# A change to a kernel

A Trainium2 kernel in Tile. Each change is traced through the code before it is run; then its result is given, and at the end why.

## The inputs

From the reference program:

~~~python
D_MODEL = 1024
BATCH = 1
SEQ = 1024
DEPTH = 1
DEC_BATCH = 8
DEC_SEQ = 4
PAST_LEN = 8192
PAGE_SIZE = 128
D_MIX = 2 * D_MODEL
POOL_WIDTH = D_MIX // 4
POOL_WINDOWS = (2, 4, 8, 16)
POOL_GROUPS = len(POOL_WINDOWS)
POOL_GDIM = POOL_WIDTH // POOL_GROUPS
POOL_BUF = max(POOL_WINDOWS) - 1
SSD_WIDTH = D_MIX // 2
SSD_HEAD_DIM = 64
SSD_HEADS = SSD_WIDTH // SSD_HEAD_DIM
SSD_GROUPS = 2
SSD_HPG = SSD_HEADS // SSD_GROUPS
SSD_STATE = 128
SSD_CHUNK = 128
SSD_GN = SSD_GROUPS * SSD_STATE
SSD_CONV_DIM = SSD_WIDTH + 2 * SSD_GN
CONV_WIDTH = 4
LRU_WIDTH = D_MIX // 4
LRU_HEADS = 8
LRU_HDIM = LRU_WIDTH // LRU_HEADS
LRU_C = 8.0
N_MEM = 256
MEM_HEADS = 4
MEM_HDIM = D_MODEL // MEM_HEADS
D_FF = -(-8 * D_MODEL // (3 * 256)) * 256
EPS = 1e-6
OFF_POOL = 0
OFF_Z = OFF_POOL + POOL_WIDTH
OFF_XBC = OFF_Z + SSD_WIDTH
OFF_DT = OFF_XBC + SSD_CONV_DIM
OFF_GATE = OFF_DT + SSD_HEADS
OFF_LRU = OFF_GATE + LRU_WIDTH
N_IN = OFF_LRU + LRU_WIDTH
F32 = jnp.float32
~~~

The reference program's inputs, by name, type and shape:

~~~text
x_prompt: float32 [1, 1024, 1024]
x_sample: float32 [8, 4, 1024]
mem_prompt: float32 [1, 256, 1024]
state_pool: float32 [1, 8, 15, 512]
state_ssd_conv: float32 [1, 8, 3, 1536]
state_ssd: float32 [1, 8, 16, 64, 128]
state_lru_conv: float32 [1, 8, 3, 512]
state_lru: float32 [1, 8, 512]
cache_mem_k: float32 [1, 8, 256, 4, 256]
cache_mem_v: float32 [1, 8, 256, 4, 256]
norm_mix: float32 [1, 1024]
w_in: float32 [1, 1024, 4112]
pool_w: float32 [1, 4, 128, 128]
pool_scale: float32 [1, 512]
ssd_conv_w: float32 [1, 4, 1536]
ssd_conv_b: float32 [1, 1536]
ssd_dt_bias: float32 [1, 16]
ssd_a_log: float32 [1, 16]
ssd_d: float32 [1, 16]
ssd_norm: float32 [1, 1024]
lru_conv_w: float32 [1, 4, 512]
lru_conv_b: float32 [1, 512]
lru_wa: float32 [1, 8, 64, 64]
lru_ba: float32 [1, 8, 64]
lru_wx: float32 [1, 8, 64, 64]
lru_bx: float32 [1, 8, 64]
lru_lambda: float32 [1, 512]
w_out: float32 [1, 2048, 1024]
norm_mem: float32 [1, 1024]
w_mem_q: float32 [1, 1024, 1024]
w_mem_k: float32 [1, 1024, 1024]
w_mem_v: float32 [1, 1024, 1024]
w_mem_o: float32 [1, 1024, 1024]
norm_ffn: float32 [1, 1024]
w_ffn_gate: float32 [1, 1024, 2816]
w_ffn_up: float32 [1, 1024, 2816]
w_ffn_down: float32 [1, 2816, 1024]
norm_final: float32 [1024]
~~~

## The kernel

This version passes the check below. Parts that the changes do not touch are left out, as marked.

~~~python
import heapq
import itertools
from contextlib import ExitStack
import concourse.bass as bass
import concourse.tile as tile
from concourse import mybir
from concourse._compat import with_exitstack
F32 = mybir.dt.float32
F32R = mybir.dt.float32r
AF = mybir.ActivationFunctionType
OP = mybir.AluOpType
PSUM = bass.MemoryType.PSUM
P = 128
SEQ, NB, NS = 1024, 8, 4
ST = NB * NS
T = SEQ + ST
CW = 352
NCH = 3
LASTP = SEQ - 2 * CW
DM = 1024
KD = DM // P
FF = 2816
FT = FF // P
FGROUPS = ((0, 6), (6, 6), (12, 6), (18, 4))
POOL_WINDOWS = (2, 4, 8, 16)
EPS = 1e-6
NCK = SEQ // P
CY = 15 + CW
def _offsets():
    widths = dict(conv=16 * 5, pscale=4, gmix=8, gmem=8, gffn=8, gfin=8, gssd=8, dskip=8, alog=16, dtb=16,
                  lba=4, lbx=4, lam=4, lh0=32, sconv=288, lconv=96, icnt=64)
    out, at = {}, 0
    for k, w in widths.items():
        out[k] = (at, at + w)
        at += w
    return out, at
COFF, NCONST = _offsets()
MOFF = dict(tri=(0, 128), ident=(128, 256), tris=(256, 352), blk=(352, 448), bsel=(448, 456))
NMASK = 456
# ... lines 40 to 43 left out
NSMALL = _at
@with_exitstack
def hybrid_step(ctx, tc, xT, memT, consts_d, masks_d, wbd_d, poolw_d, spool_d, w_kv, w_xbc, w_dt, w_lg, w_pool, w_z, h0_d,
                w_out1, w_out2, w_q, kc_d, vc_d, w_o, w_gu, w_down,
                yT, ktT, vN, smallo, pssd, sssd):
    nc = tc.nc
    ctx.enter_context(tc.manual_schedule(engines={mybir.EngineType.PE}))
    cp = ctx.enter_context(tc.tile_pool(name="cp", bufs=1))
    wp = ctx.enter_context(tc.tile_pool(name="wp", bufs=2))
    sl = ctx.enter_context(tc.tile_pool(name="sl", bufs=28))
    ps = ctx.enter_context(tc.tile_pool(name="ps", bufs=4, space=PSUM))
    dr = ctx.enter_context(tc.tile_pool(name="dr", bufs=1, space=bass.MemoryType.DRAM))
    cnt = [0]
    def nm(s):
        cnt[0] += 1
        return f"{s}{cnt[0]}"
    def slot(dt=F32, name="s"):
        return sl.tile([P, T], dt, tag="slot", name=nm(name))
    now, queue = [0], []
    def spawn(gen):
        step(gen)
    def step(gen):
        n = next(gen, None)
        if n is not None:
            heapq.heappush(queue, (now[0] + n, next(order), gen))
    def tick():
        now[0] += 1
        while queue and queue[0][0] <= now[0]:
            step(heapq.heappop(queue)[2])
    def drain():
        while queue:
            tick()
    order = itertools.count()
    def mmps():
        return ps.tile([P, CW], F32, tag="mm", name=nm("mm"), bufs=4)
    def smps(shape=(P, 512), name="sm"):
        return ps.tile(list(shape), F32, tag="sm", name=nm(name), bufs=4)
    def load_split(src, n):
        hi = wp.tile([P, n], F32R, tag="whi", name=nm("whi"), bufs=2, padded_shape=[P, 1024])
        lo = wp.tile([P, n], F32R, tag="wlo", name=nm("wlo"), bufs=2, padded_shape=[P, 1024])
        split_into(src, n, hi, lo)
        return hi, lo
    def split_into(src, n, hi, lo):
        for a in range(0, n, 512):
            b = min(a + 512, n)
            raw = wp.tile([P, b - a], F32, tag="wraw", name=nm("wraw"), bufs=3, padded_shape=[P, 512])
            nc.sync.dma_start(raw, src[:, a:b])
            nc.scalar.activation(hi[:, a:b], raw, AF.Copy)
            nc.vector.tensor_tensor(lo[:, a:b], raw, hi[:, a:b].bitcast(F32), op=OP.subtract)
    def load_split_whole(src):
        raw = slot(name="kvw")[:, :DM]
        nc.sync.dma_start(raw, src)
        hi = wp.tile([P, DM], F32R, tag="whi", name=nm("whi"), bufs=2)
        lo = wp.tile([P, DM], F32R, tag="wlo", name=nm("wlo"), bufs=2)
        nc.scalar.activation(hi, raw, AF.Copy)
        nc.vector.tensor_tensor(lo, raw, hi.bitcast(F32), op=OP.subtract)
        return hi, lo
    def strips():
        lists = [(w_xbc[m], DM) for m in (8, 10, 0, 1, 2, 3, 9, 11, 4, 5, 6, 7)]
        lists += [(w_pool[g], DM) for g in range(4)]
        lists += [(w_lg[4 * j + t], DM) for t in range(4) for j in range(2)]
        lists += [(w_z[m], DM) for m in range(8)]
        lists += [(w_out2[m], DM) for m in range(8)] + [(w_out1[m], DM) for m in range(8)]
        lists += [(w_q[m], DM) for m in range(8)]
        lists += [(w_o[g, m], 512) for g in range(2) for m in range(8)]
        for f0, nf in FGROUPS:
            lists += [(w_gu[j, f], DM) for f in range(f0, f0 + nf) for j in range(2)]
            if f0 + nf < FT:
                lists += [(w_down[m, :, f0 * P:(f0 + nf) * P], nf * P) for m in range(8)]
        ahead = None
        for s, n in lists:
            w, ahead = ahead, load_split(s, n)
            if w is not None:
                yield w
        yield ahead
    weights = strips()
    def unit(out, w, xs, cols, kk):
        whi, wlo = w
        for k in range(kk):
            a, b = k * P, k * P + P
            xh, xl = xs[k]
            nc.tensor.matmul(out, whi[:, a:b], xh[:, cols], start=k == 0, stop=False)
            nc.tensor.matmul(out, whi[:, a:b], xl[:, cols], start=False, stop=False)
            nc.tensor.matmul(out, wlo[:, a:b], xh[:, cols], start=False, stop=k == kk - 1)
            if k == kk // 2 - 1:
                tick()
        tick()
    def ch(c):
        return slice(c * CW, (c + 1) * CW)
    cst = cp.tile([P, NCONST], F32, name="cst")
    msk = cp.tile([P, NMASK], F32, name="msk")
    ones = cp.tile([P, P], F32, name="ones")
    nc.vector.memset(ones, 1.0)
    def cc(name, i=None, n=1):
        a, b = COFF[name]
        return cst[:, a:b] if i is None else cst[:, a + i:a + i + n]
    def mk(name):
        a, b = MOFF[name]
        return msk[:, a:b]
    ident = mk("ident")
    tri = mk("tri")
    tris = mk("tris")[:ST]
    sp = ctx.enter_context(tc.tile_pool(name="sp", bufs=2))
    ready = [True] * NCH
    def rstd(c, acc, rbc, n0=0, n1=2):
        ready[c] = False
        yield n0
        pv = smps(name="pv")
        w = (P, P, CW - 2 * P)
        for t in range(3):
            nc.tensor.matmul(pv[:w[t], t:t + 1], acc[:, t * P:t * P + w[t]], ones[:, :1], start=True, stop=True)
        v = sp.tile([P, 3], F32, tag="nv", name=nm("nv"))
        r = sp.tile([P, 3], F32, tag="nr", name=nm("nr"))
        q = sp.tile([P, 3], F32, tag="nq", name=nm("nq"))
        nc.gpsimd.memset(v, 1.0)
        nc.vector.tensor_scalar(v[:, :2], pv[:, :2], 1.0 / DM, EPS, op0=OP.mult, op1=OP.add)
        nc.vector.tensor_scalar(v[:w[2], 2:], pv[:w[2], 2:3], 1.0 / DM, EPS, op0=OP.mult, op1=OP.add)
        nc.scalar.activation(q, v, AF.Sqrt)
        nc.vector.reciprocal(r, q)
        nc.vector.tensor_tensor(q, r, r, op=OP.mult)
        nc.vector.tensor_tensor(q, q, v, op=OP.mult)
        nc.vector.tensor_scalar(q, q, -0.5, 1.5, op0=OP.mult, op1=OP.add)
        nc.vector.tensor_tensor(r, r, q, op=OP.mult)
        yield n1
        pb = smps(name="pb")
        for t in range(3):
            nc.tensor.transpose(pb[:, t * P:t * P + w[t]], r[:w[t], t:t + 1].to_broadcast([w[t], P]), ident[:w[t], :w[t]])
        nc.scalar.activation(rbc[:, ch(c)], pb[:, :CW], AF.Copy)
        ready[c] = True
    def scaled(c, fn):
        while not ready[c]:
            yield 1
        fn()
    def square_into(acc, src, first, tmp):
        if first:
            nc.scalar.activation(acc, src, AF.Square)
        else:
            nc.scalar.activation(tmp, src, AF.Square)
            nc.gpsimd.tensor_tensor(acc, acc, tmp, op=OP.add)
    def upair(hi, lo, src, gname, m, cols):
        nc.scalar.activation(hi[:, cols], src, AF.Copy, scale=cc(gname, m))
        nc.vector.scalar_tensor_tensor(lo[:, cols], src, cc(gname, m), hi[:, cols].bitcast(F32), op0=OP.mult, op1=OP.subtract)
    kv_dram = dr.tile([P, KD * 256], F32, name="kv_dram")
    v_dram = dr.tile([P, 2 * DM], F32, name="v_dram")
    ya_dram = dr.tile([P, 8, T], F32, name="ya_dram")
    h_dram = dr.tile([P, 8, T], F32, name="h_dram")
    mx_ = ExitStack()
    tp = mx_.enter_context(tc.tile_pool(name="tp", bufs=2))
    sd = mx_.enter_context(tc.tile_pool(name="sd", bufs=1))
    outs = sd.tile([P, NSMALL], F32, name="outs")
    def so(name):
        a, b = SOFF[name]
        return outs[:, a:b]
    nc.sync.dma_start(msk, masks_d)
    mhi = [slot(F32R, "mhi")[:, :DM].rearrange("p (k m) -> p k m", k=4) for _ in range(2)]
    mlo = [slot(F32R, "mlo")[:, :DM].rearrange("p (k m) -> p k m", k=4) for _ in range(2)]
    for j in range(2):
        mr = slot(name="mraw")[:, :DM].rearrange("p (k m) -> p k m", k=4)
        for k in range(4):
            nc.sync.dma_start(mr[:, k, :], memT[(4 * j + k) * P:(4 * j + k + 1) * P, :])
        nc.scalar.activation(mhi[j], mr, AF.Copy)
        nc.vector.tensor_tensor(mlo[j], mr, mhi[j].bitcast(F32), op=OP.subtract)
    mpairs = [(mhi[k // 4][:, k % 4, :], mlo[k // 4][:, k % 4, :]) for k in range(KD)]
    u = []
    rb0 = slot(name="rbc")
    acc = slot(name="acc")
    xs = []
    def load_x(k):
        x = slot(name="x")
        nc.sync.dma_start(x, xT[k * P:(k + 1) * P, :])
        if k == 0:
            nc.sync.dma_start(cst, consts_d)
        square_into(acc, x, k == 0, slot(name="sq") if k else None)
        xs.append(x)
    kvw = [load_split_whole(w_kv[0])]
    for m in range(8):
        kvw.append(load_split_whole(w_kv[m + 1]))
        load_x(m)
        pk = ps.tile([P, 256], F32, tag="mm", name=nm("pk"), bufs=4)
        unit(pk, kvw[m], mpairs, slice(0, 256), KD)
        kt = tp.tile([P, 256], F32, tag="cy", name=nm("kt"), bufs=5, padded_shape=[P, CY])
        nc.scalar.activation(kt, pk, AF.Copy)
        nc.scalar.dma_start(kv_dram[:, m * 256:(m + 1) * 256], kt)
        nc.scalar.dma_start(ktT[m * P:(m + 1) * P, :], kt)
    pv = [ps.tile([P, 512], F32, tag="mm", name=nm("pvv"), bufs=4) for _ in range(4)]
    for k in range(KD):
        if k < KD - 1:
            kvw.append(load_split_whole(w_kv[9 + k]))
        whi, wlo = kvw[8 + k]
        if k == 3:
            for c in range(NCH):
                spawn(rstd(c, acc[:, ch(c)], rb0, 1, 2))
        for i in range(2):
            for j in range(2):
                a, e = slice(i * P, (i + 1) * P), slice(j * 512, (j + 1) * 512)
                hi, lo = mpairs[k]
                nc.tensor.matmul(pv[2 * i + j], hi[:, a], whi[:, e], start=k == 0, stop=False)
                nc.tensor.matmul(pv[2 * i + j], lo[:, a], whi[:, e], start=False, stop=False)
                nc.tensor.matmul(pv[2 * i + j], hi[:, a], wlo[:, e], start=False, stop=k == KD - 1)
        tick()
    drain()
    for k in range(KD):
        hi, lo = slot(F32R, "uh"), slot(F32R, "ul")
        nc.vector.scalar_tensor_tensor(xs[k], xs[k], cc("gmix", k), rb0, op0=OP.mult, op1=OP.mult)
        nc.scalar.activation(hi, xs[k], AF.Copy)
        (nc.gpsimd if k % 2 else nc.vector).tensor_tensor(lo, xs[k], hi.bitcast(F32), op=OP.subtract)
        u.append((hi, lo))
    for i in range(2):
        for j in range(2):
            vn = sd.tile([P, 512], F32, tag="seg", name=nm("vn"), bufs=3)
            if j:
                nc.scalar.activation(vn, pv[2 * i + j], AF.Copy)
            else:
                nc.vector.tensor_copy(vn, pv[2 * i + j])
            nc.scalar.dma_start(v_dram[:, i * DM + j * 512:i * DM + j * 512 + 512], vn)
            nc.scalar.dma_start(vN[i * P:(i + 1) * P, j * 512:j * 512 + 512], vn)
    def softplus(p, x, n):
        tt = lambda tag: tp.tile([P, n], F32, tag=tag, name=nm("sp"), bufs=1, padded_shape=[P, CY])
# ... lines 262 to 275 left out
    wdt = tp.tile([P, KD * 16], F32, tag="cy", name="wdt", bufs=5, padded_shape=[P, CY])
    nc.sync.dma_start(wdt, w_dt)
    wdt3 = wdt.rearrange("p (k n) -> p k n", k=KD)
    dtT = slot(name="dtT")
    dpad = slot(F32R, name="dpad")[:, :DM]
    dpad3 = dpad.rearrange("p (k n) -> p k n", k=KD)
    nc.gpsimd.memset(dpad.bitcast(F32), 0.0)
    nc.scalar.activation(dpad3[:, :, :16], wdt3, AF.Copy)
    nc.vector.tensor_tensor(dpad3[:, :, 32:48], wdt3, dpad3[:, :, :16].bitcast(F32), op=OP.subtract)
    dA = sd.tile([P, 144], F32, name="dA")
    dAh = sd.tile([P, 128], F32R, name="dAh")
    dAl = sd.tile([P, 128], F32R, name="dAl")
    trir = sd.tile([P, P], F32R, name="trir")
    nc.gpsimd.tensor_copy(trir, tri)
    acs = sd.tile([P, 144], F32, name="acs")
    dst = sd.tile([P, 144], F32, name="dst")
    eacs = sd.tile([P, 144], F32, name="eacs")
    cd = sd.tile([P, 256], F32, name="cd")
    dt = sd.tile([P, 144], F32, name="dt")
    m4 = sd.tile([P, 4], F32, name="m4")
    hb = sd.tile([P, 8], F32, name="hb")
# ... lines 297 to 303 left out
    def time_steps():
        dts = tp.tile([48, 96], F32, tag="cy", name="dts", bufs=5, padded_shape=[P, CY])
# ... lines 306 to 311 left out
        dtx = tp.tile([P, 144], F32, tag="cy", name="dtx", bufs=5, padded_shape=[P, CY])
# ... lines 313 to 319 left out
        aneg = sd.tile([P, 16], F32, name="aneg")
# ... lines 321 to 326 left out
        dAb = tp.tile([ST, NB, 16], F32, tag="cy", name="dAb", bufs=5, padded_shape=[P, 23, 16])
# ... lines 328 to 330 left out
        spl = sd.tile([P, 4], F32, name="spl")
# ... lines 332 to 356 left out
    def conv_unit(c, psum, conv_i, sstate, pout, sout, prev, y):
        raw = tp.tile([P, 3 + CW], F32, tag="raw", name=nm("raw"), bufs=3)
# ... lines 359 to 368 left out
        if c == 2:
            rs = tp.tile([P, NB, 7], F32, tag="rs", name=nm("rs"), bufs=2)
# ... lines 371 to 378 left out
    def xbc_proj(tiles):
        for m in tiles:
# ... lines 381 to 383 left out
            for c in range(NCH):
                p = mmps()
                unit(p, w, u, ch(c), KD)
                y = tp.tile([P, CW], F32, tag="cy", name=nm("cy"), bufs=5, padded_shape=[P, CY])
# ... lines 388 to 393 left out
    def ssd_prompt(g):
        Bt, Ct = xbc[8 + g], xbc[10 + g]
        hs = sd.tile([P, 512], F32, tag=f"h{g}", name=nm("h"), bufs=1)
# ... lines 397 to 400 left out
        def first(c):
            segs = []
            for q in range(2):
# ... lines 404 to 410 left out
                seg = sd.tile([P, 4, P], F32, tag="seg", name=nm("seg"), bufs=3)
# ... lines 412 to 420 left out
            cbm = sd.tile([P, P], F32, tag="cbm", name=nm("cbm"), bufs=2)
            nc.vector.tensor_tensor(cbm, pcb[:, :P], tri, op=OP.mult)
            btok = sd.tile([P, P], F32, tag="btok", name=nm("btok"), bufs=2)
# ... lines 424 to 427 left out
            xdt = sd.tile([P, 512], F32, tag="xdt", name=nm("xdt"), bufs=2)
            nc.vector.tensor_tensor(r8(xdt), r8(px), bc8(dt, c), op=OP.mult)
            xdd = sd.tile([P, 512], F32, tag="xdd", name=nm("xdd"), bufs=1)
# ... lines 431 to 434 left out
        def second(c, segs, xdt, xdd, btok):
            yt = sd.tile([P, 512], F32, tag="yt", name=nm("yt"), bufs=1)
            if c:
                po = smps(name="po")
# ... lines 439 to 441 left out
            pst = smps(name="pst")
# ... lines 443 to 456 left out
        def third(c, yt):
            py = smps(name="py")
            for j in range(4):
                nc.tensor.transpose(py[:, j * P:(j + 1) * P], yt[:, j * P:(j + 1) * P], ident)
            for j in range(4):
                m = 4 * g + j
                nc.vector.scalar_tensor_tensor(xbc[m][:, tk(c)], xbc[m][:, tk(c)], cc("dskip", m), py[:, j * P:(j + 1) * P],
                                               op0=OP.mult, op1=OP.add)
# ... lines 465 to 476 left out
    def ssd_sample(g):
# ... lines 478 to 480 left out
        cs = sd.tile([P, ST], F32, tag="cs", name=nm("cs"), bufs=1)
        nc.gpsimd.tensor_copy(cs, Ct[:, tk])
        rep3 = lambda t: t[:, None, tk].to_broadcast([P, 3, ST])
        ex = sd.tile([ST, 8, 64], F32, tag="hx", name=nm("ex"), bufs=1, padded_shape=[P, 8, 64])
        nc.vector.tensor_copy(ex, eacs[:ST, hsl][:, :, None].to_broadcast([ST, 8, 64]))
        r3 = [tp.tile([P, 96], F32, tag="r3", name=nm("r3"), bufs=5) for _ in range(5)]
# ... lines 487 to 494 left out
        ebc = sd.tile([P, 4, ST], F32, tag="ebc", name=nm("ebc"), bufs=1)
# ... lines 496 to 498 left out
        cbm = sd.tile([ST, ST], F32, tag="cbms", name=nm("cbms"), bufs=1)
        nc.vector.tensor_tensor(cbm, pcb[:ST, :ST], tris[:, :ST], op=OP.mult)
        nc.tensor.transpose(pcb[:96, P:2 * P], r3[4], ident)
        b3 = sd.tile([96, P], F32R, tag="b3", name=nm("b3"), bufs=1)
# ... lines 503 to 508 left out
        xdt = sd.tile([96, 512], F32, tag=f"h{g}", name=nm("xdts"), bufs=1, padded_shape=[P, 512])
        nc.vector.tensor_tensor(r8(xdt), r8(px[:96]), bcs(dt), op=OP.mult)
        xdd = sd.tile([96, 512], F32, tag="hx", name=nm("xdds"), bufs=1, padded_shape=[P, 512])
        nc.gpsimd.tensor_tensor(r8(xdd), r8(xdt), bcs(dst), op=OP.mult)
        x3 = sd.tile([96, 512], F32R, tag="x3", name=nm("x3"), bufs=1)
# ... lines 514 to 520 left out
        seg = sd.tile([ST, 8, ST], F32, tag="segs", name=nm("segs"), bufs=1)
# ... lines 522 to 527 left out
        ysm = sd.tile([P, 4, ST], F32, tag="ysm", name=nm("ysm"), bufs=1)
# ... lines 529 to 533 left out
        yof = sd.tile([P, 4, ST], F32, tag="yof", name=nm("yof"), bufs=1)
        for b in range(NB):
            h0 = sd.tile([P, 512], F32, tag="hx" if b % 2 else f"h{g}", name=nm("h0"), bufs=1)
            nc.sync.dma_start(h0, h0_d[b, :, g * 512:(g + 1) * 512])
            bm = sd.tile([96, P], F32R, tag="bm", name=nm("bm"), bufs=2)
# ... lines 539 to 556 left out
    def ssd():
        yield from ssd_prompt(0)
        spawn(ssd_sample(0))
        yield from ssd_prompt(1)
        yield from ssd_sample(1)
    def lru_unit(t, c, p, raw, wbd, a, s, xgs):
        xc = tp.tile([P, CW], F32, tag="cy", name=nm("xc"), bufs=5, padded_shape=[P, CY])
# ... lines 564 to 566 left out
        pr = smps((P, CW), name="pr")
# ... lines 568 to 570 left out
        lt = lambda n: tp.tile([P, CW], F32, tag="l" + n, name=nm("l" + n), bufs=1, padded_shape=[P, CY])
        tr, ti, th = lt("r"), lt("i"), lt("h")
        ac, sc = a[:, ch(c)], s[:, ch(c)]
        nc.scalar.activation(tr, pr, AF.Tanh, scale=0.5, bias=hb[:, t:t + 1])
# ... lines 575 to 579 left out
        xg = tp.tile([P, CW], F32, tag="px", name=nm("xg"), bufs=3, padded_shape=[P, CY])
# ... lines 581 to 591 left out
        tv = tp.tile([P, NB], F32, tag="tv", name=nm("tv"), bufs=2)
# ... lines 593 to 598 left out
    def gate_unit(t, c, p, s):
        gt = tp.tile([P, CW], F32, tag="cy", name=nm("gt"), bufs=5, padded_shape=[P, CY])
        nc.scalar.activation(gt, p, AF.Gelu_apprx_tanh)
        yield 4
        nc.vector.tensor_tensor(gt, s[:, ch(c)], gt, op=OP.mult)
        nc.scalar.dma_start(ya_dram[:, 4 + t, ch(c)], gt)
    def lru():
        for t in range(4):
            wbd = sd.tile([P, 2, P], F32, tag="wbd", name=nm("wbd"), bufs=2)
# ... lines 608 to 620 left out
    H = 15
    def pool_unit(g, win, c, p, raws, pw):
        n = CW if c < 2 else LASTP
        raw = tp.tile([P, H + CW], F32, tag="px", name=nm("praw"), bufs=3)
# ... lines 625 to 630 left out
        if c == 2:
            rs = tp.tile([P, NB, H + NS], F32, tag="prs", name=nm("prs"), bufs=1)
# ... lines 633 to 636 left out
        pl = tp.tile([P, CW], F32, tag="cy", name=nm("pl"), bufs=5, padded_shape=[P, CY])
        s, L, d, i, lo = raw, H + n, 1, 0, 0
        while d < win:
            o = tp.tile([P, H + CW], F32, tag=("li", "lh")[i], name=nm("pws"), bufs=1)
# ... lines 641 to 644 left out
        if c == 0:
            e = tp.tile([P, 16], F32, tag="pe", name=nm("pe"), bufs=1)
            nc.vector.tensor_tensor(e, s[:, H:H + 16], cc("icnt", g * 16, 16), op=OP.mult)
            nc.vector.tensor_tensor(pl[:, :16], e, raw[:, H:H + 16], op=OP.subtract)
        if c == 2:
            s, d, i, lo = rs, 1, 0, 0
            while d < win:
                o = tp.tile([P, NB, H + NS], F32, tag=f"psb{i}", name=nm("psb"), bufs=1)
# ... lines 653 to 659 left out
        ya = tp.tile([P, CW], F32, tag="lr", name=nm("ya"), bufs=1, padded_shape=[P, CY])
        nc.scalar.activation(ya, pp, AF.Copy, scale=cc("pscale", g))
        nc.scalar.dma_start(ya_dram[:, g, ch(c)], ya)
    def pool():
        for g, win in enumerate(POOL_WINDOWS):
            pw = sd.tile([P, P], F32, tag="wbd", name=nm("pw"), bufs=2, padded_shape=[P, 2 * P])
            nc.sync.dma_start(pw, poolw_d[:, g])
            w = next(weights)
            raws = []
            for c in range(NCH):
                p = mmps()
                unit(p, w, u, ch(c), KD)
                spawn(pool_unit(g, win, c, p, raws, pw))
    z_pairs = []
    z_acc = []
    def z_proj(ms):
        for m in ms:
            if m == 0:
                z_acc.extend(sd.tile([P, CW], F32, tag="seg", name=nm("zacc"), bufs=3, padded_shape=[P, 512]) for _ in range(NCH))
# ... lines 679 to 681 left out
            for c in range(NCH):
                p = mmps()
                unit(p, w, u, ch(c), KD)
                zt = tp.tile([P, CW], F32, tag="cy", name=nm("zt"), bufs=5, padded_shape=[P, CY])
# ... lines 686 to 688 left out
                sq = tp.tile([P, CW], F32, tag="cy", name=nm("sq"), bufs=5, padded_shape=[P, CY]) if m else None
# ... lines 690 to 701 left out
    for m in range(3, 8):
        z_pairs.append((slot(F32R, "zh"), slot(F32R, "zl")))
    for c in range(NCH):
        for m in range(3, 8):
            upair(*z_pairs[m], xbc[m][:, ch(c)], "gssd", m, ch(c))
    mx_.close()
    rp = ctx.enter_context(tc.tile_pool(name="rp", bufs=1))
    rbc = rp.tile([P, T], F32, name="rbc")
    bp_ = ExitStack()
    bp = bp_.enter_context(tc.tile_pool(name="bp", bufs=1))
    h = [bp.tile([P, T], F32, tag="h", name=nm("h"), bufs=8) for _ in range(8)]
    for m in range(8):
        nc.sync.dma_start(h[m], xT[m * P:(m + 1) * P, :])
    for c in range(NCH):
        spawn(rstd(c, z_acc[c], rbc, 1, 2))
    ypairs = []
    def reload():
        for i in range(8):
            t = bp.tile([P, T], F32, tag="yr", name=nm("yr"), bufs=2)
            nc.sync.dma_start(t, ya_dram[:, i, :])
            hi, lo = slot(F32R, "yh"), slot(F32R, "yl")
            nc.scalar.activation(hi, t, AF.Copy)
            nc.vector.tensor_tensor(lo, t, hi.bitcast(F32), op=OP.subtract)
            ypairs.append((hi, lo))
            yield 5
    spawn(reload())
    for m in range(8):
        w = next(weights)
        for c in range(NCH):
            p = mmps()
            unit(p, w, z_pairs, ch(c), 8)
            def evac(m=m, c=c, p=p):
                t = bp.tile([P, CW], F32, tag="ev", name=nm("ev"), bufs=3)
                nc.vector.tensor_tensor(t, p, rbc[:, ch(c)], op=OP.mult)
                nc.gpsimd.tensor_tensor(h[m][:, ch(c)], h[m][:, ch(c)], t, op=OP.add)
            spawn(scaled(c, evac))
    drain()
    u = [(slot(F32R, "uh"), slot(F32R, "ul")) for _ in range(8)]
    def residual(m, c, p, acc, first, gname, tmp, last=True):
        hc = h[m][:, ch(c)]
        nc.vector.tensor_tensor(hc, hc, p, op=OP.add)
        if last:
            square_into(acc, hc, first, tmp)
            if gname:
                upair(*u[m], hc, gname, m, ch(c))
    acc = [rp.tile([P, CW], F32, tag=f"acc{c}", name=nm("acc"), bufs=1) for c in range(NCH)]
    for m in range(8):
        w = next(weights)
        for c in range(NCH):
            p = mmps()
            unit(p, w, ypairs, ch(c), 8)
            tmp = bp.tile([P, CW], F32, tag="ev", name=nm("ev"), bufs=3)
            residual(m, c, p, acc[c], m == 0, "gmem", tmp)
            if m == 7:
                spawn(rstd(c, acc[c], rbc, 2, 2))
        nc.scalar.dma_start(h_dram[:, m, :], h[m])
    bp_.close()
    s2 = ctx.enter_context(tc.tile_pool(name="s2", bufs=1))
    slot2 = lambda dt, name: s2.tile([P, T], dt, tag="slot2", name=nm(name), bufs=6)
    with ExitStack() as at:
        ap = at.enter_context(tc.tile_pool(name="ap", bufs=1))
        kts = [slot2(F32, "kt")[:, :DM].rearrange("p (k m) -> p k m", k=4) for _ in range(2)]
        vts = [slot2(F32, "vt")[:, :DM] for _ in range(2)]
        for i in range(2):
            nc.sync.dma_start(kts[i], kv_dram[:, i * DM:(i + 1) * DM].rearrange("p (k m) -> p k m", k=4))
            nc.sync.dma_start(vts[i], v_dram[:, i * DM:(i + 1) * DM])
        o = [None] * 8
        qq = [None] * 8
        def softmax(src, rows, out):
            mx = sp.tile([P, 1], F32, tag="mx", name=nm("mx"), bufs=4)
            sm = sp.tile([P, 1], F32, tag="smx", name=nm("smx"), bufs=4)
            nc.vector.tensor_reduce(mx[:rows], src, axis=mybir.AxisListType.X, op=OP.max)
            nc.vector.tensor_scalar(mx[:rows], mx[:rows], -1.0 / 16, None, op0=OP.mult)
            nc.scalar.activation(out, src, AF.Exp, scale=1.0 / 16, bias=mx[:rows], accum_out=sm[:rows])
            nc.vector.reciprocal(sm[:rows], sm[:rows])
            nc.vector.tensor_scalar(out, out, sm[:rows], None, op0=OP.mult)
        def q_proj(ms):
            for m in ms:
                qq[m] = slot(name="q")
                w = next(weights)
                for c in range(NCH):
                    p = mmps()
                    unit(p, w, u, ch(c), KD)
                    spawn(scaled(c, lambda m=m, c=c, p=p: nc.vector.tensor_tensor(qq[m][:, ch(c)], p, rbc[:, ch(c)], op=OP.mult)))
        def sample_head(hd):
            q = qq[2 * hd:2 * hd + 2]
            pst = smps(name="pst_")
            for bb in range(4):
                kb = ap.tile([P, 2, 2, 256], F32, tag="kvb", name=nm("kb"), bufs=4)
                nc.sync.dma_start(kb, kc_d[hd, bb])
                for j in range(2):
                    b = 2 * bb + j
                    for i in range(2):
                        for k in range(2):
                            nc.tensor.matmul(pst[:, i * ST + b * NS:i * ST + (b + 1) * NS], kb[:, j, k, i * P:(i + 1) * P],
                                             q[k][:, SEQ + b * NS:SEQ + (b + 1) * NS], start=k == 0, stop=k == 1)
            st = ap.tile([P, 2, ST], F32, tag="st", name=nm("st"), bufs=2)
            nc.vector.tensor_copy(st, pst[:, :2 * ST].rearrange("p (i r) -> p i r", i=2))
            yield 2
            pz = smps(name="pz")
            for i in range(2):
                nc.tensor.transpose(pz[:ST, i * P:(i + 1) * P], st[:, i, :], ident)
            pr = ap.tile([P, 256], F32, tag="prob", name=nm("probs"), bufs=4)
            softmax(pz[:ST, :256], ST, pr[:ST])
            yield 3
            pz2 = smps(name="pz2")
            for i in range(2):
                nc.tensor.transpose(pz2[:, i * ST:(i + 1) * ST], pr[:ST, i * P:(i + 1) * P], ident[:ST, :ST])
            st = ap.tile([P, 2, ST], F32, tag="st", name=nm("st"), bufs=2)
            nc.vector.tensor_copy(st, pz2[:, :2 * ST].rearrange("p (i r) -> p i r", i=2))
            yield 2
            po = smps(name="pos")
            for bb in range(4):
                vb = ap.tile([P, 2, 2, 256], F32, tag="kvb", name=nm("vb"), bufs=4)
                nc.sync.dma_start(vb, vc_d[hd, bb])
                for j in range(2):
                    b = 2 * bb + j
                    for jj in range(2):
                        for i in range(2):
                            nc.tensor.matmul(po[:, jj * ST + b * NS:jj * ST + (b + 1) * NS], vb[:, j, i, jj * P:(jj + 1) * P],
                                             st[:, i, b * NS:(b + 1) * NS], start=i == 0, stop=i == 1)
            for jj in range(2):
                nc.scalar.activation(o[2 * hd + jj][:, SEQ:], po[:, jj * ST:(jj + 1) * ST], AF.Copy)
        def head(hd):
            q = qq[2 * hd:2 * hd + 2]
            for m in (2 * hd, 2 * hd + 1):
                o[m] = slot(name="o")
            spawn(sample_head(hd))
            prs, ptts = {}, {}
            for lt in range(14):
                if lt < 8:
                    cols = slice(lt * P, (lt + 1) * P)
                    pss = smps((P, 256), name="pss")
                    for k in range(2):
                        m = 2 * hd + k
                        nc.tensor.matmul(pss, q[k][:, cols], kts[m // 4][:, m % 4, :], start=k == 0, stop=k == 1)
                    prs[lt] = ap.tile([P, 256], F32, tag="prob", name=nm("prob"), bufs=4)
                    softmax(pss, P, prs[lt])
                if 2 <= lt < 10:
                    i = lt - 2
                    if i % 4 == 0:
                        ptts[i // 4] = ap.tile([P, 2, 512], F32, tag="ptt", name=nm("ptt"), bufs=2)
                    ppt = smps((P, 256), name="ppt")
                    for j in range(2):
                        nc.tensor.transpose(ppt[:, j * P:(j + 1) * P], prs[i][:, j * P:(j + 1) * P], ident)
                    nc.scalar.activation(ptts[i // 4][:, :, i % 4 * P:(i % 4 + 1) * P], ppt.rearrange("p (i l) -> p i l", i=2), AF.Copy)
                if lt in (7, 8, 11, 12):
                    half, j = (0, lt - 7) if lt < 10 else (1, lt - 11)
                    poa = smps(name="poa")
                    for i in range(2):
                        a = hd * 256 + j * P
                        nc.tensor.matmul(poa, vts[i][:, a:a + P], ptts[half][:, i, :], start=i == 0, stop=i == 1)
                    nc.scalar.activation(o[2 * hd + j][:, half * 512:half * 512 + 512], poa, AF.Copy)
                yield 1
        def opairs(g):
            r = []
            for m in range(4 * g, 4 * g + 4):
                hi, lo = slot(F32R, "oh"), slot(F32R, "ol")
                for c in range(NCH):
                    nc.scalar.activation(hi[:, ch(c)], o[m][:, ch(c)], AF.Copy)
                    nc.vector.tensor_tensor(lo[:, ch(c)], o[m][:, ch(c)], hi[:, ch(c)].bitcast(F32), op=OP.subtract)
                r.append((hi, lo))
            return r
        q_proj((0, 1))
        for hd in range(3):
            spawn(head(hd))
            q_proj((2 * hd + 2, 2 * hd + 3))
        op0 = opairs(0)
        h = [slot2(F32, "h") if m < 2 else slot(name="h") for m in range(8)]
        for m in range(8):
            nc.sync.dma_start(h[m], h_dram[:, m, :])
        spawn(head(3))
        def w_o_half(g, op):
            for m in range(8):
                w = next(weights)
                for c in range(NCH):
                    p = mmps()
                    unit(p, w, op, ch(c), 4)
                    if g:
                        tmp = ap.tile([P, CW], F32, tag="ev", name=nm("ev"), bufs=2)
                        residual(m, c, p, acc[c], m == 0, "gffn", tmp)
                        if m == 7:
                            spawn(rstd(c, acc[c], rbc, 2, 2))
                    else:
                        residual(m, c, p, None, False, None, None, last=False)
        w_o_half(0, op0)
        drain()
        op1 = opairs(1)
        acc = [rp.tile([P, CW], F32, tag=f"acc{c}", name=nm("acc"), bufs=1) for c in range(NCH)]
        u = [(slot(F32R, "uh"), slot2(F32R, "ul") if m < 4 else slot(F32R, "ul")) for m in range(8)]
        w_o_half(1, op1)
    with tc.tile_pool(name="fp", bufs=1) as fp:
        def hidden(f0, nf):
            hid = []
            for f in range(f0, f0 + nf):
                wg = next(weights)
                wu = next(weights)
                hh = slot(F32R, "hh")
                hl = slot(F32R, "hl") if f - f0 < 4 else fp.tile([P, T], F32R, tag="hl", name=nm("hl"), bufs=2)
                for c in range(NCH):
                    pg, pu = mmps(), mmps()
                    unit(pg, wg, u, ch(c), KD)
                    unit(pu, wu, u, ch(c), KD)
                    def evac(c=c, pg=pg, pu=pu, hh=hh, hl=hl):
                        t1 = fp.tile([P, CW], F32, tag="t1", name=nm("t1"), bufs=2)
                        t2 = fp.tile([P, CW], F32, tag="t2", name=nm("t2"), bufs=2)
                        nc.vector.tensor_tensor(t1, pg, rbc[:, ch(c)], op=OP.mult)
                        nc.scalar.activation(t1, t1, AF.Silu)
                        nc.vector.tensor_tensor(t2, pu, rbc[:, ch(c)], op=OP.mult)
                        nc.vector.tensor_tensor(t2, t2, t1, op=OP.mult)
                        nc.scalar.activation(hh[:, ch(c)], t2, AF.Copy)
                        nc.vector.tensor_tensor(hl[:, ch(c)], t2, hh[:, ch(c)].bitcast(F32), op=OP.subtract)
                    spawn(scaled(c, evac))
                hid.append((hh, hl))
            return hid
        for f0, nf in FGROUPS[:-1]:
            hid = hidden(f0, nf)
            for m in range(8):
                w = next(weights)
                for c in range(NCH):
                    p = mmps()
                    unit(p, w, hid, ch(c), nf)
                    nc.vector.tensor_tensor(h[m][:, ch(c)], h[m][:, ch(c)], p, op=OP.add)
        f0, nf = FGROUPS[-1]
        hid = hidden(f0, nf)
        ws = []
        for m in range(8):
            t = slot(F32R, "wd")
            split_into(w_down[m, :, f0 * P:(f0 + nf) * P], nf * P, t[:, :nf * P], t[:, nf * P:2 * nf * P])
            ws.append((t[:, :nf * P], t[:, nf * P:2 * nf * P]))
        acc = [rp.tile([P, CW], F32, tag=f"acc{c}", name=nm("acc"), bufs=1) for c in range(NCH)]
        def finish(c):
            yield from rstd(c, acc[c], rbc, 2, 2)
            for m in range(8):
                hc = h[m][:, ch(c)]
                nc.vector.scalar_tensor_tensor(hc, hc, cc("gfin", m), rbc[:, ch(c)], op0=OP.mult, op1=OP.mult)
                nc.sync.dma_start(yT[m * P:(m + 1) * P, ch(c)], hc)
        for c in range(NCH):
            for m in range(8):
                p = mmps()
                unit(p, ws[m], hid, ch(c), nf)
                tmp = fp.tile([P, CW], F32, tag="ev", name=nm("ev"), bufs=2)
                residual(m, c, p, acc[c], m == 0, None, tmp)
            spawn(finish(c))
        drain()
_OUTS = dict(yT=(DM, T), ktT=(DM, 256), vN=(256, DM), smallo=(P, NSMALL), pssd=(P, DM), sssd=(NB, P, DM))
def _layout(i):
    import numpy as np
    c = np.ascontiguousarray
    def strips(w, kk=None):
        k, m = w.shape
        return c(w.reshape(k // P, P, m // P, P).transpose(2, 1, 0, 3).reshape(m // P, P, k))
    def feat(v):
        f = v.shape[-1]
        v = v.reshape(-1, f // P, P)
        return c(v.transpose(2, 1, 0)).reshape(P, -1)
    def rows(v):
        return np.broadcast_to(v.reshape(1, -1), (P, v.size))
    w_in = i["w_in"][0]
    off = np.cumsum([0, 512, 1024, 1536, 16, 512, 512])
    part = [w_in[:, a:b] for a, b in zip(off[:-1], off[1:])]
    a = {}
    a["xT"] = c(np.concatenate([i["x_prompt"][0].T, i["x_sample"].reshape(ST, DM).T], axis=1))
    a["memT"] = c(i["mem_prompt"][0].T)
    conv = np.concatenate([np.concatenate([i["ssd_conv_w"][0], i["ssd_conv_b"]]), np.concatenate([i["lru_conv_w"][0], i["lru_conv_b"]])], axis=1)
# ... lines 967 to 979 left out
    m[:ST, 256:352] = np.tile((ss <= ls) & (ss // NS == ls // NS), 3)
    m[:ST, 352:448] = np.tile(ss // NS == ls // NS, 3)
# ... lines 982 to 985 left out
        for hd in range(8):
# ... lines 987 to 991 left out
    a["w_kv"] = np.concatenate([strips(i["w_mem_k"][0]), i["w_mem_v"][0].reshape(KD, P, DM)])
# ... lines 993 to 1015 left out
    def back(name, *lead):
        a, b = SOFF[name]
        n = int(np.prod(lead))
        return c(s[:, a:b].reshape(P, -1, n).transpose(2, 1, 0).reshape(1, *lead, -1))
# ... lines 1020 to 1025 left out
def kernel(**inputs):
    import numpy as np
    import concourse.bacc as bacc
    from concourse.bass_utils import run_bass_kernel_spmd
    arrays = _layout({k: np.asarray(v) for k, v in inputs.items()})
    nc = bacc.Bacc("TRN2", target_bir_lowering=False, num_devices=1)
    args = {k: nc.dram_tensor(k, a.shape, mybir.dt.from_np(a.dtype), kind="ExternalInput").ap() for k, a in arrays.items()}
    args |= {k: nc.dram_tensor(k, s, F32, kind="ExternalOutput").ap() for k, s in _OUTS.items()}
    with tile.TileContext(nc) as tc:
        hybrid_step(tc, **args)
    r = run_bass_kernel_spmd(nc, [arrays], core_ids=[0])
    return _unlayout(r.results[0])
~~~

## The check

Each version is built for the chip and then run in the instruction-level simulator with its race detector on. The run must end, and the outputs must be finite and agree with the reference within bounds. A version can fail by a data race, a semaphore race, a deadlock, NaN or inf, wrong values, a read of memory that it has not written, or a refusal by the build. The simulator fills memory that was never written with NaN and refuses most reads of bytes that still belong to an earlier tile. Tile gives a tile its slot at its first write; tiles of one tag take their slots in the order in which the code first writes them, while other ready work may be reordered; a deadlock over slots is found when the kernel is built.

## Change 1, to the kernel above

~~~diff
--- before.py
+++ after.py
@@ -90,14 +90,6 @@
             nc.sync.dma_start(raw, src[:, a:b])
             nc.scalar.activation(hi[:, a:b], raw, AF.Copy)
             nc.vector.tensor_tensor(lo[:, a:b], raw, hi[:, a:b].bitcast(F32), op=OP.subtract)
-    def load_split_whole(src):
-        raw = slot(name="kvw")[:, :DM]
-        nc.sync.dma_start(raw, src)
-        hi = wp.tile([P, DM], F32R, tag="whi", name=nm("whi"), bufs=2)
-        lo = wp.tile([P, DM], F32R, tag="wlo", name=nm("wlo"), bufs=2)
-        nc.scalar.activation(hi, raw, AF.Copy)
-        nc.vector.tensor_tensor(lo, raw, hi.bitcast(F32), op=OP.subtract)
-        return hi, lo
     def strips():
         lists = [(w_xbc[m], DM) for m in (8, 10, 0, 1, 2, 3, 9, 11, 4, 5, 6, 7)]
         lists += [(w_pool[g], DM) for g in range(4)]
@@ -194,15 +186,25 @@
     def so(name):
         a, b = SOFF[name]
         return outs[:, a:b]
-    nc.sync.dma_start(msk, masks_d)
     mhi = [slot(F32R, "mhi")[:, :DM].rearrange("p (k m) -> p k m", k=4) for _ in range(2)]
     mlo = [slot(F32R, "mlo")[:, :DM].rearrange("p (k m) -> p k m", k=4) for _ in range(2)]
+    mr = [slot(name="mraw")[:, :DM].rearrange("p (k m) -> p k m", k=4) for _ in range(2)]
+    raws = [slot(name="kvw")[:, :DM] for _ in range(4)]
+    def kv_strip(i):
+        hi, lo = slot(F32R, "kvh")[:, :DM], slot(F32R, "kvl")[:, :DM]
+        nc.sync.dma_start(raws[i % 4], w_kv[i])
+        nc.scalar.activation(hi, raws[i % 4], AF.Copy)
+        nc.vector.tensor_tensor(lo, raws[i % 4], hi.bitcast(F32), op=OP.subtract)
+        return hi, lo
+    kvw = []
+    mem3 = memT.rearrange("(k p) m -> p k m", p=P)
     for j in range(2):
-        mr = slot(name="mraw")[:, :DM].rearrange("p (k m) -> p k m", k=4)
-        for k in range(4):
-            nc.sync.dma_start(mr[:, k, :], memT[(4 * j + k) * P:(4 * j + k + 1) * P, :])
-        nc.scalar.activation(mhi[j], mr, AF.Copy)
-        nc.vector.tensor_tensor(mlo[j], mr, mhi[j].bitcast(F32), op=OP.subtract)
+        nc.sync.dma_start(mr[j], mem3[:, 4 * j:4 * j + 4, :])
+        for k in range(0, 4, 2):
+            nc.scalar.activation(mhi[j][:, k:k + 2], mr[j][:, k:k + 2], AF.Copy)
+            nc.vector.tensor_tensor(mlo[j][:, k:k + 2], mr[j][:, k:k + 2], mhi[j][:, k:k + 2].bitcast(F32), op=OP.subtract)
+        if j == 0:
+            kvw.append(kv_strip(0))
     mpairs = [(mhi[k // 4][:, k % 4, :], mlo[k // 4][:, k % 4, :]) for k in range(KD)]
     u = []
     rb0 = slot(name="rbc")
@@ -211,14 +213,15 @@
     def load_x(k):
         x = slot(name="x")
         nc.sync.dma_start(x, xT[k * P:(k + 1) * P, :])
-        if k == 0:
-            nc.sync.dma_start(cst, consts_d)
         square_into(acc, x, k == 0, slot(name="sq") if k else None)
         xs.append(x)
-    kvw = [load_split_whole(w_kv[0])]
+    kvw.append(kv_strip(1))
     for m in range(8):
-        kvw.append(load_split_whole(w_kv[m + 1]))
         load_x(m)
+        kvw.append(kv_strip(m + 2))
+        if m == 3:
+            nc.sync.dma_start(cst, consts_d)
+            nc.sync.dma_start(msk, masks_d)
         pk = ps.tile([P, 256], F32, tag="mm", name=nm("pk"), bufs=4)
         unit(pk, kvw[m], mpairs, slice(0, 256), KD)
         kt = tp.tile([P, 256], F32, tag="cy", name=nm("kt"), bufs=5, padded_shape=[P, CY])
@@ -227,8 +230,8 @@
         nc.scalar.dma_start(ktT[m * P:(m + 1) * P, :], kt)
     pv = [ps.tile([P, 512], F32, tag="mm", name=nm("pvv"), bufs=4) for _ in range(4)]
     for k in range(KD):
-        if k < KD - 1:
-            kvw.append(load_split_whole(w_kv[9 + k]))
+        if k < KD - 2:
+            kvw.append(kv_strip(10 + k))
         whi, wlo = kvw[8 + k]
         if k == 3:
             for c in range(NCH):
@@ -757,7 +760,7 @@
         nc.scalar.dma_start(h_dram[:, m, :], h[m])
     bp_.close()
     s2 = ctx.enter_context(tc.tile_pool(name="s2", bufs=1))
-    slot2 = lambda dt, name: s2.tile([P, T], dt, tag="slot2", name=nm(name), bufs=6)
+    slot2 = lambda dt, name: s2.tile([P, T], dt, tag="slot2", name=nm(name), bufs=5)
     with ExitStack() as at:
         ap = at.enter_context(tc.tile_pool(name="ap", bufs=1))
         kts = [slot2(F32, "kt")[:, :DM].rearrange("p (k m) -> p k m", k=4) for _ in range(2)]
@@ -783,50 +786,52 @@
                     p = mmps()
                     unit(p, w, u, ch(c), KD)
                     spawn(scaled(c, lambda m=m, c=c, p=p: nc.vector.tensor_tensor(qq[m][:, ch(c)], p, rbc[:, ch(c)], op=OP.mult)))
-        def sample_head(hd):
-            q = qq[2 * hd:2 * hd + 2]
-            pst = smps(name="pst_")
+        blk8 = ap.tile([P, NB, ST], F32, name="blk8")
+        nc.gpsimd.memset(blk8, 0.0)
+        for b in range(NB):
+            nc.gpsimd.memset(blk8[:, b, b * NS:(b + 1) * NS], 1.0)
+        def load_cache(src, hd):
+            t = [ap.tile([P, 2, 2, 256], F32, tag="kvb", name=nm("kvb"), bufs=4) for _ in range(4)]
             for bb in range(4):
-                kb = ap.tile([P, 2, 2, 256], F32, tag="kvb", name=nm("kb"), bufs=4)
-                nc.sync.dma_start(kb, kc_d[hd, bb])
-                for j in range(2):
-                    b = 2 * bb + j
-                    for i in range(2):
-                        for k in range(2):
-                            nc.tensor.matmul(pst[:, i * ST + b * NS:i * ST + (b + 1) * NS], kb[:, j, k, i * P:(i + 1) * P],
-                                             q[k][:, SEQ + b * NS:SEQ + (b + 1) * NS], start=k == 0, stop=k == 1)
-            st = ap.tile([P, 2, ST], F32, tag="st", name=nm("st"), bufs=2)
-            nc.vector.tensor_copy(st, pst[:, :2 * ST].rearrange("p (i r) -> p i r", i=2))
+                nc.sync.dma_start(t[bb], src[hd, bb])
+            return t
+        def sample_head(hd, kb):
+            qz = ap.tile([P, 2, NB, ST], F32, tag="qz", name=nm("qz"), bufs=1)
+            for k in range(2):
+                nc.gpsimd.tensor_tensor(qz[:, k], qq[2 * hd + k][:, None, SEQ:].to_broadcast([P, NB, ST]), blk8, op=OP.mult)
             yield 2
-            pz = smps(name="pz")
+            pss = smps((ST, 256), name="psa")
+            for b in range(NB):
+                for k in range(2):
+                    nc.tensor.matmul(pss, qz[:, k, b, :], kb[b // 2][:, b % 2, k, :], start=b + k == 0, stop=b + k == NB)
+            vb = load_cache(vc_d, hd)
+            pr = ap.tile([P, 256], F32, tag="prob", name=nm("probs"), bufs=4)
+            softmax(pss, ST, pr[:ST])
+            yield 3
+            ppt = smps(name="ppa")
             for i in range(2):
-                nc.tensor.transpose(pz[:ST, i * P:(i + 1) * P], st[:, i, :], ident)
-            pr = ap.tile([P, 256], F32, tag="prob", name=nm("probs"), bufs=4)
-            softmax(pz[:ST, :256], ST, pr[:ST])
+                nc.tensor.transpose(ppt[:, i * ST:(i + 1) * ST], pr[:ST, i * P:(i + 1) * P], ident[:ST, :ST])
+            pz = ap.tile([P, 2, NB, ST], F32, tag="qz", name=nm("pz"), bufs=1)
+            for i in range(2):
+                nc.vector.tensor_tensor(pz[:, i], ppt[:, None, i * ST:(i + 1) * ST].to_broadcast([P, NB, ST]), blk8, op=OP.mult)
             yield 3
-            pz2 = smps(name="pz2")
-            for i in range(2):
-                nc.tensor.transpose(pz2[:, i * ST:(i + 1) * ST], pr[:ST, i * P:(i + 1) * P], ident[:ST, :ST])
-            st = ap.tile([P, 2, ST], F32, tag="st", name=nm("st"), bufs=2)
-            nc.vector.tensor_copy(st, pz2[:, :2 * ST].rearrange("p (i r) -> p i r", i=2))
+            po = smps((ST, 256), name="poz")
+            for b in range(NB):
+                for i in range(2):
+                    nc.tensor.matmul(po, pz[:, i, b, :], vb[b // 2][:, b % 2, i, :], start=b + i == 0, stop=b + i == NB)
+            os_ = ap.tile([ST, 256], F32, tag="os", name=nm("os"), bufs=1)
+            nc.scalar.activation(os_, po, AF.Copy)
             yield 2
-            po = smps(name="pos")
-            for bb in range(4):
-                vb = ap.tile([P, 2, 2, 256], F32, tag="kvb", name=nm("vb"), bufs=4)
-                nc.sync.dma_start(vb, vc_d[hd, bb])
-                for j in range(2):
-                    b = 2 * bb + j
-                    for jj in range(2):
-                        for i in range(2):
-                            nc.tensor.matmul(po[:, jj * ST + b * NS:jj * ST + (b + 1) * NS], vb[:, j, i, jj * P:(jj + 1) * P],
-                                             st[:, i, b * NS:(b + 1) * NS], start=i == 0, stop=i == 1)
-            for jj in range(2):
-                nc.scalar.activation(o[2 * hd + jj][:, SEQ:], po[:, jj * ST:(jj + 1) * ST], AF.Copy)
+            pot = smps(name="pot")
+            for j in range(2):
+                nc.tensor.transpose(pot[:, j * ST:(j + 1) * ST], os_[:, j * P:(j + 1) * P], ident[:ST, :ST])
+            for j in range(2):
+                nc.scalar.activation(o[2 * hd + j][:, SEQ:], pot[:, j * ST:(j + 1) * ST], AF.Copy)
         def head(hd):
             q = qq[2 * hd:2 * hd + 2]
             for m in (2 * hd, 2 * hd + 1):
                 o[m] = slot(name="o")
-            spawn(sample_head(hd))
+            spawn(sample_head(hd, kbs[hd]))
             prs, ptts = {}, {}
             for lt in range(14):
                 if lt < 8:
@@ -862,14 +867,18 @@
                     nc.vector.tensor_tensor(lo[:, ch(c)], o[m][:, ch(c)], hi[:, ch(c)].bitcast(F32), op=OP.subtract)
                 r.append((hi, lo))
             return r
+        kbs = [load_cache(kc_d, 0)]
         q_proj((0, 1))
         for hd in range(3):
+            if hd:
+                kbs.append(load_cache(kc_d, hd))
             spawn(head(hd))
             q_proj((2 * hd + 2, 2 * hd + 3))
         op0 = opairs(0)
-        h = [slot2(F32, "h") if m < 2 else slot(name="h") for m in range(8)]
+        h = [slot2(F32, "h") if m < 1 else slot(name="h") for m in range(8)]
         for m in range(8):
             nc.sync.dma_start(h[m], h_dram[:, m, :])
+        kbs.append(load_cache(kc_d, 3))
         spawn(head(3))
         def w_o_half(g, op):
             for m in range(8):
@@ -881,7 +890,7 @@
                         tmp = ap.tile([P, CW], F32, tag="ev", name=nm("ev"), bufs=2)
                         residual(m, c, p, acc[c], m == 0, "gffn", tmp)
                         if m == 7:
-                            spawn(rstd(c, acc[c], rbc, 2, 2))
+                            spawn(rstd(c, acc[c], rbc, 4, 2))
                     else:
                         residual(m, c, p, None, False, None, None, last=False)
         w_o_half(0, op0)
~~~

### Trace

**Step 1. The diff in order.**
- `load_split_whole` is removed. Tags `whi`/`wlo` now serve only `load_split`.
- The prologue gains `mr` x2, `raws` x4 and a `kv_strip` whose `kvh`/`kvl` come from tag `slot` (28 buffers). `memT` is read through `mem3`.
- The loads of `cst` and `msk` move to `m == 3`. Strips run two ahead.
- `slot2` goes from 6 to 5 buffers.
- `sample_head` is rewritten with `blk8`, `qz`, `os` in `ap`, and with `psa`, `ppa`, `poz`, `pot` in PSUM tag `sm`.
- `load_cache` allocates four `kvb` tiles per call. The key caches are loaded before the heads.
- `h` takes one `slot2` tile and seven `slot` tiles (before: two and six).
- `rstd` after `w_o_half(1)` gets n0 = 4.

**Step 2. Strip indices.** Strips 0 and 1 come first, then `kv_strip(m + 2)` gives 2..9, and `kv_strip(10 + k)` for k < 6 gives 10..15. At m=0 `kvw` holds 0..2, and `kvw[8 + k]` at k=7 is strip 15, present. `w_kv` has 8 + 8 strips, so no index leaves it.

**Step 3. Prologue slots.** Does the new load on tag `slot` block itself? Long-lived tiles are `mhi`/`mlo` 4, `raws` 4, `xs` 8, `acc` 1, later `rb0` 1, making 18. Strips live around unit m are m, m+1, m+2, which is 6, plus `sq` 1: 25 of 28. Older strips are freed by PE units traced earlier. When `u` is built, `raws`, `mhi`, `mlo` and the strips are past their last reader and `xs[k]` drops one per k. At k=7: 16 + 1 + 1 = 18. It fits.

**Step 4. `raws` reuse.** The DMA of strip 4 overwrites `raws[0]`, read by the ACT copy and the DVE subtract of strip 0. These are accesses through the same tile, so Tile's WAR tracking puts the wait on the DMA.

**Step 5. Moved constants.** `ident` is first read by the `pb` transpose of `rstd`, spawned at k == 3 of the V loop. `cst` is first read at `cc("gmix", k)`. Both loads are traced at m == 3, earlier. `mem3[:, 4*j:4*j+4, :]` has p first and k second, the same contents as the four former DMAs, and the multi-row split is on the DRAM side.

**Step 6. Sample attention algebra.** `qz[:, k, b, :]` is [128, 32] with only columns 4b..4b+3 nonzero. With rhs `kb[b // 2][:, b % 2, k, :]` of [128, 256] it adds batch b's scores into rows 4b..4b+3. `start` is b + k == 0, true only at (0,0). `stop` is b + k == 8, true only at (7,1). Sixteen matmuls make one group in a tile of its own, 1 KiB of a bank. The value side has the same form, and `os_` [32, 256] is transposed by two [32, 128] blocks into [128, 32] each. The values are right. `blk8` is memset to 0 and then given ones, both before `qz`.

**Step 7. Operands.** GpSimd multiplies `qq` by `blk8`, both SBUF. VectorE multiplies `ppt` (PSUM) by `blk8` (SBUF), one PSUM input, which the Trainium skill's page on PSUM permits. Outputs are fp32. These are legal.

**Step 8. Caches.** Tag `kvb` has four buffers. For head 0 the K tiles take all four. The V tiles come after the K matmuls in the trace, and their release depends only on PE work already traced. K for head 1 is traced after `q_proj((2, 3))`, 12 ticks after `head(0)` was spawned. `sample_head(0)` steps at +2, +5, +8, +10, so its V matmuls are already traced. The same spacing holds for head 2. The order is K, V, K, V, without a cycle.

**Step 9. The n0 = 4 delay.** With c=0 spawned at tick t, `ready[0]` returns at t+6, `ready[1]` at t+8, `ready[2]` at t+10. The first gate/up pair for c=0 ends at t+8 and `evac` runs at once. The four `mm` banks are not exhausted by waiting.

**Step 10. SBUF bytes.** `slot2` gives back 1056 × 4 = 4224 B. `ap` adds `blk8` 1024, `qz` 2048, `os` 1024 and loses `st` 2 × 256 = 512, so +3584. The net is −640 B per partition. The space shrinks.

**Step 11. `slot2` counts.** `kts` 2, `vts` 2 and `h[0]` make 5. After head 3 the first four are free, and `slot2(F32R, "ul") if m < 4` takes them: again 5. This tag is exactly full.

**Step 12. Tag `slot` in the attention tail.** At `w_o_half(1)`: `h[1..7]` 7, `op1` 8, `uh` 8, `ul` for m = 4..7 4. That is 27 of 28 once `op0` and `o` are released, so it passes.

**Step 13. Tag `slot` in the feed-forward.** Which tiles are live in the first group, (0, 6)?
- `h[1..7]`: 7, each updated by `h[m][:, ch(c)]` after the down units and read until `finish`.
- `uh`: 8, read by `unit(pg, wg, u, ch(c), KD)` in all four groups.
- `ul`, m = 4..7: 4, likewise.
- `hh` for f = 0..5: 6. `hl` for f = 0..3: 4, by `slot(F32R, "hl") if f - f0 < 4 else fp.tile(...)`.

The total is 7 + 12 + 10 = 29 against `bufs=28`. Before the change `h` used 6, and the sum was exactly 28. The diff touches neither `bufs=28` nor the `hl` threshold.

**Step 14. Can one of the 29 be released in time?** In first-write order `hh0, hl0, ... hh3, hl3, hh4, hh5`, the nine up to `hh4` fill 19 + 9 = 28. `hh5` needs a slot at its evacuation copy. `hh0..hh4` and `hl0..hl3` are held until the down units `unit(p, w, hid, ch(c), nf)`. Each of these reads `hid[5]` at k=5, and the last of them comes at m=7. `u` is held by the later groups, and those gate units follow the down units on the manually ordered PE. `h` is held by additions after those same down units. `op1` and everything older have already been counted as free. So `hh5` waits for a release that itself waits for `hh5`. Reordering other ready work breaks none of these dependences.

**Step 15. Weighing.** Parts of several helpers are left out, but every tile in the count of step 13 is printed. Nothing earlier in the printed lines fails: algebra, strip indices, moved loads, caches and bytes all close. The one fault is certain on every schedule: moving `h[1]` into tag `slot` makes 29 tiles necessary where 28 exist. The forecast is a slot deadlock at the first feed-forward group, found while the kernel is built.

Verdict before the run: it deadlocks (chance of passing: 3 in 100).

### Result

The version deadlocked.

~~~text
DeadlockException: Deadlock detected!
Tile nv2567_17404 (needed by I-17407, InstMemset from kernel.py::150) is waiting for a slot of tag 'nv' of pool 'sp' (bufs=2); all of that tag's slots are held by nv2526_17073, nv2547_17245.
Tile hh1959_11896 (needed by I-11954, InstActivation from kernel.py::921) is waiting for a slot of tag 'slot' of pool 'sl' (bufs=28); all of that tag's slots are held by h1605_9660, h1606_9661, h1607_9662, h1608_9663, h1609_9664, h1610_9665, h1611_9666, hh1838_10869, hh1871_11112, hh1893_11308, hh1915_11504, hh1937_11700, hl1839_10870, hl1872_11113, hl1894_11309, hl1916_11505, uh1737_10308, uh1739_10310, uh1741_10312, uh1743_10314, uh1745_10316, uh1747_10318, uh1749_10320, uh1751_10322, ul1746_10317, ul1748_10319, ul1750_10321, ul1752_10323.
Tile t21972_12065 (needed by I-12068, InstTensorTensor from kernel.py::919) is waiting for a slot of tag 't2' of pool 'fp' (bufs=2); all of that tag's slots are held by t21964_11949, t21968_12007.
Tile whi1980_12142 (needed by I-12146, InstActivation from kernel.py::91) is waiting for a slot of tag 'whi' of pool 'wp' (bufs=2); all of that tag's slots are held by whi1955_11886, whi1973_12072.
Tile wraw1990_12218 (needed by I-12219, InstDMACopy from kernel.py::90) is waiting for a slot of tag 'wraw' of pool 'wp' (bufs=3); all of that tag's slots are held by wraw1982_12144, wraw1983_12148, wraw1989_12214.
If the tiles on a line above must be live at the same time, raise bufs= for their tag or give some of them another tag.
  line 1043, in kernel: with tile.TileContext(nc) as tc:
~~~

## Trying a fix

Steps 13 and 14 found this fault: `hh1959` is the sixth `hh`, and tag `slot` with `bufs=28` is held by 7 `h`, 5 `hh`, 4 `hl`, 8 `uh` and 4 `ul`. One more tile must leave `sl`; `fp` can take the fourth `hl`.

~~~diff
--- before.py
+++ after.py
@@ -907,5 +907,5 @@
                 wu = next(weights)
                 hh = slot(F32R, "hh")
-                hl = slot(F32R, "hl") if f - f0 < 4 else fp.tile([P, T], F32R, tag="hl", name=nm("hl"), bufs=2)
+                hl = slot(F32R, "hl") if f - f0 < 3 else fp.tile([P, T], F32R, tag="hl", name=nm("hl"), bufs=3)
                 for c in range(NCH):
                     pg, pu = mmps(), mmps()
~~~

Tag `slot` then holds 7 + 12 + 6 + 3 = 28 tiles, and `fp` holds `hl` for the last three strips of a six-strip group. The `fp` pool grows by 4224 B, which `slot2` gave back, and at 21120 B it stays below the closed `ap`. Both tags are exactly full, but their next tiles wait only for down units already traced. What remains is a second fault in the attention rewrite that the deadlock hid, which looks unlikely. Chance of passing: 89 in 100.

The patched version passed the check.

The run confirms the count of 28 and that no second fault was hidden in what the check exercises; the patched version was not run on a chip. The patch cures the fault for the check and keeps all of the change; only in the feed-forward phase does it use again the 4224 bytes gained in `slot2`. The forecast's "only for down units already traced" is too narrow: six of the `wd` tiles in `ws` wait for the last gate and up units, also already traced.

## Why change 1 failed

A tag must have a buffer for every tile that its own next release depends on. Here that release lies in the down units, which read the whole group of hidden pairs. The lines `h = [slot2(F32, "h") if m < 1 else slot(name="h") for m in range(8)]` and `bufs=5` moved one long-lived tile into the tag. Before the change `h` took six slots there, which filled it exactly.

On a chip. The build stops while the instructions are being ordered, so no program exists and nothing reaches a chip.

The trace in hindsight. The forecast was right, and steps 13 and 14 decided it. The pass of the patched version, which keeps the rest of the change, bears out the conclusions of steps 3, 6, 8, 9 and 12: prologue slots, sample attention values, cache order, the later `rstd` and the tail at 27 of 28. The count that gave the finding rested on no left-out line.

To carry over. When a change moves a long-lived tile from one tag to another, recount the receiving tag at every later phase in which that tile is still live, including phases the diff does not touch.
